# A change to a kernel

A Trainium2 kernel in Tile. Each change is traced through the code before it is run; then its result is given, and at the end why.

## The inputs

From the reference program:

~~~python
D_MODEL = 1024
BATCH = 1
SEQ = 512
DEPTH = 2
DEC_BATCH = 8
DEC_SEQ = 1
PAST_LEN = 4096
PAGE_SIZE = 128
D_INNER = D_MODEL
N_HEADS = 4
HEAD_DIM = D_INNER // N_HEADS
MCONV_W = 4
CCONV_W = 31
CHUNK = 64
N_SPLITS = 7
EPS = 1e-6
kernel_name = "hybrid_mlstm_conformer_conv_decode_step"
_first_inputs = setup_inputs
~~~

The reference program's inputs, by name, type and shape:

~~~text
x_prompt: float32 [1, 512, 1024]
x_sample: float32 [8, 1, 1024]
c_prompt: float32 [1, 1024]
c_sample: float32 [8, 1024]
state_mlstm_C: float32 [2, 8, 4, 256, 256]
state_mlstm_n: float32 [2, 8, 4, 256]
state_mlstm_m: float32 [2, 8, 4]
state_mlstm_conv: float32 [2, 8, 3, 1024]
state_conv: float32 [2, 8, 30, 1024]
w_ada: float32 [2, 1024, 3072]
b_ada: float32 [2, 3072]
norm_w: float32 [2, 1024]
w_in: float32 [2, 1024, 7168]
mconv_w: float32 [2, 4, 1024]
mconv_b: float32 [2, 1024]
w_q: float32 [2, 4, 256, 256]
w_k: float32 [2, 4, 256, 256]
w_v: float32 [2, 4, 256, 256]
w_gate: float32 [2, 3072, 8]
b_gate: float32 [2, 8]
gn_w: float32 [2, 1024]
skip: float32 [2, 1024]
w_br_m: float32 [2, 1024, 1024]
cconv_w: float32 [2, 31, 1024]
cconv_b: float32 [2, 1024]
cln_w: float32 [2, 1024]
cln_b: float32 [2, 1024]
w_br_c: float32 [2, 1024, 1024]
w_out: float32 [2, 1024, 1024]
final_norm_w: float32 [1024]
~~~

## The kernel

This version passes the check below. Parts that the changes do not touch are left out, as marked.

~~~python
from contextlib import ExitStack
import numpy as np
import concourse.bacc as bacc
import concourse.bass as bass
import concourse.tile as tile
from concourse import mybir
from concourse.bass_utils import run_bass_kernel_spmd
from concourse.masks import make_identity
F32 = mybir.dt.float32
F32R = mybir.dt.float32r
I32 = mybir.dt.int32
AF = mybir.ActivationFunctionType
ALU = mybir.AluOpType
AX = mybir.AxisListType
PSUM = bass.MemoryType.PSUM
DRAM = bass.MemoryType.DRAM
L = 2
D = 1024
KT = D // 128
TP = 512
TS = 8
T = TP + TS
HT = T // 2
QT = T // 4
H = 4
DH = 256
# ... lines 27 to 29 left out
S0 = 24
EPS = 1e-6
NEG = -1e30
NPAIR = 40
RAWB = 2
S8B = 3
WB = 3
T5B = 4
LOW = 1000
O_BADA = 0
O_NORM = 24
O_WG = 0
O_MCB = O_WG + 192
O_GN = O_MCB + 8
O_SKIP = O_GN + 8
O_CCB = O_SKIP + 8
O_CLW = O_CCB + 8
O_CLB = O_CLW + 8
O_MCW = O_CLB + 8
O_CCW = O_MCW + KT * W4
NV = O_CCW + KT * W31
PR_GAB = 0
PR_XM = 8
PR_ZM = 12
PR_GMB = 16
PR_ZC = 24
PR_GC = 28
PR_BRC = 32
PR_OUT = 36
def build(nc, tc, ctx, ap):
    def pool(name, bufs=1, **kw):
        return ctx.enter_context(tc.tile_pool(name=name, bufs=bufs, **kw))
    const = pool("const")
    big = pool("big")
    wts = pool("wts")
    s8 = pool("s8")
    tmp = pool("tmp")
    sml = pool("sml")
    psp = pool("psp", space=PSUM)
    dr = pool("dr", space=DRAM)
    v, s, g, te = nc.vector, nc.scalar, nc.gpsimd, nc.tensor
    ident = const.tile([128, 128], F32, name="ident")
    make_identity(nc, ident)
    sel32 = const.tile([128, 32], F32, name="sel32")
    selt = tmp.tile([128, 32], F32, tag="t520", bufs=T5B, name="selt")
    v.tensor_tensor(out=sel32, in0=ident[:, 0:32], in1=ident[:, 32:64], op=ALU.add)
    v.tensor_tensor(out=selt, in0=ident[:, 64:96], in1=ident[:, 96:128], op=ALU.add)
    v.tensor_tensor(out=sel32, in0=sel32, in1=selt, op=ALU.add)
    unused = const.tile([128, 1], F32, name="unused")
    v.tensor_reduce(out=unused, in_=sel32[:, 0:S0], op=ALU.add, axis=AX.X)
    ones = const.tile([128, 128], F32, name="ones")
    v.memset(ones, 1.0)
    selg = const.tile([128, 48], F32, name="selg")
    v.memset(selg, 0.0)
    v.tensor_copy(selg[:, 0:16].rearrange("p (i h) -> p i h", i=4),
                  sel32[:, 0:4].unsqueeze(1).to_broadcast([128, 4, 4]))
    v.tensor_copy(selg[:, 32:48].rearrange("p (i h) -> p i h", i=4),
                  sel32[:, 4:8].unsqueeze(1).to_broadcast([128, 4, 4]))
    selr = const.tile([48, 16], F32R, name="selr")
    v.memset(selr.bitcast(F32), 0.0)
    s.copy(selr[0:16], ident[0:16, 0:16])
    s.copy(selr[32:48], ident[0:16, 0:16])
    identr = const.tile([128, 128], F32R, name="identr")
    s.copy(identr, ident)
    mneg0 = tmp.tile([128, 128], F32, tag="t520", bufs=T5B, name="mneg0")
    g.memset(mneg0, 0.0)
    g.affine_select(out=mneg0, in_=mneg0, pattern=[[1, 128]], compare_op=ALU.is_ge,
                    fill=NEG, base=0, channel_multiplier=-1)
    mneg = const.tile([128, 128], F32R, name="mneg")
    s.copy(mneg, mneg0)
    mk = const.tile([16, TP], F32, name="mk")
    g.memset(mk, 1.0)
    mkv = mk.rearrange("p (b c) -> p b c", b=4)
    g.affine_select(out=mkv, in_=mkv, pattern=[[4, 4], [0, 128]], compare_op=ALU.is_gt,
                    fill=0.0, base=4, channel_multiplier=-1)
    fnw = const.tile([128, KT], F32, name="fnw")
    nc.sync.dma_start(fnw, ap["fnw"])
    zq = const.tile([128, KT * TS * TS + 32], F32, name="zq")
    v.memset(zq, 0.0)
    ur = const.tile([48, TP], F32R, name="ur")
    v.memset(ur.bitcast(F32), 0.0)
    vtok = const.tile([128, V1], F32, name="vtok")
    v.memset(vtok, 1.0)
    def pm(name):
        return psp.tile([128, 512], F32, tag="m", bufs=3, name=name)
    HALF = (slice(0, HT), slice(HT, T))
    def t520(name):
        return tmp.tile([128, T], F32, tag="t520", bufs=T5B, name=name)
    def rsqrt(vv, shape, tag):
        yi = sml.tile(shape, I32, tag="yi" + tag, bufs=1, name="yi")
        t = sml.tile(shape, F32, tag="yt" + tag, bufs=1, name="yt")
        y = yi.bitcast(F32)
        v.tensor_scalar(out=yi, in0=vv.bitcast(I32), scalar1=-0.5, scalar2=1597463007.0,
                        op0=ALU.mult, op1=ALU.add)
        for _ in range(3):
            v.tensor_tensor(out=t, in0=y, in1=y, op=ALU.mult)
            v.scalar_tensor_tensor(out=t, in0=t, scalar=-0.5, in1=vv, op0=ALU.mult, op1=ALU.mult)
            v.scalar_tensor_tensor(out=y, in0=t, scalar=1.5, in1=y, op0=ALU.add, op1=ALU.mult)
        return y
    def split_w(src, n, w=1024):
        out = []
        for i in range(n):
            sl = wts.tile([128, w], F32, tag="raw", bufs=RAWB, name="raw")
            nc.sync.dma_start(sl, src[:, i * w:(i + 1) * w])
            hi = wts.tile([128, w], F32R, tag="whi", bufs=WB, name="whi")
            lo = wts.tile([128, w], F32R, tag="wlo", bufs=WB, name="wlo")
            s.copy(hi, sl)
            g.tensor_tensor(out=lo, in0=sl, in1=hi.bitcast(F32), op=ALU.subtract)
            out.append((hi, lo))
        return out
    def dense(w, xh, xl, nk, evac):
        hi, lo = w
        for c in range(2):
            p = psp.tile([128, 512], F32, tag="d", bufs=3, name="pd")
            n = 0
            for k in range(nk):
                ws = slice(k * 128, (k + 1) * 128)
                for a, b in ((hi, xh), (hi, xl), (lo, xh)):
                    mm = te.matmul(p[:, 0:HT], a[:, ws], b[:, k, HALF[c]], start=(n == 0), stop=(n == 3 * nk - 1))
                    n += 1
            evac(HALF[c], p[:, 0:HT])
        return mm
    def col_sums(acc, src, first, last):
        for j in range(4):
            te.matmul(acc[32 * j:32 * j + 32, 0:QT], ones[:, 0:32], src[:, j * QT:(j + 1) * QT],
                      start=first, stop=last)
    def col_bcast(src, name):
        ps = []
        for c in range(2):
            p = pm(name)
            for j in range(2):
                te.matmul(p[:, j * QT:(j + 1) * QT],
                          ident[:, 64 * c + 32 * j:64 * c + 32 * j + 1].to_broadcast([128, 128]), src,
                          start=True, stop=True)
            ps.append(p[:, 0:HT])
        return ps
    def sum_sq(x):
        acc = pm("rms")
        for k in range(KT):
            sq = t520("sq")
            s.activation(sq, x[:, k, :], AF.Square)
            col_sums(acc, sq, k == 0, k == KT - 1)
        return acc
    def rstd_of(acc):
        var = sml.tile([128, QT], F32, tag="var", bufs=1, name="var")
        v.tensor_scalar(out=var, in0=acc[:, 0:QT], scalar1=1.0 / D, scalar2=EPS, op0=ALU.mult, op1=ALU.add)
        return rsqrt(var, [128, QT], "q")
    cT = const.tile([128, KT, 32], F32, name="cT")
    v.memset(cT, 0.0)
    cin = tmp.tile([128, KT, 9], F32, tag="t520", bufs=T5B, name="cin")
    nc.sync.dma_start(cin, ap["cT"])
    s.activation(cT[:, :, 0:9], cin, AF.Silu)
    def ada_chunk(l, c, tag):
        raw = big.tile([128, 4, 2, 512], F32, tag=tag, name="wada")
        for kp in range(0, 4, 2):
            nc.sync.dma_start(raw[:, kp:kp + 2], ap["w_ada"][l, c, kp:kp + 2].rearrange("a p k c -> p a k c"))
        acc = pm("ada")
        for k in range(KT):
            r = 32 * (k % 4)
            te.matmul(acc[r:r + 32, :], cT[:, k, :], raw[:, k // 2, k % 2, :], start=(k < 4), stop=(k >= 4))
        asb = t520("asb")
        s.copy(asb[:, 0:512], acc)
        return asb
    def ada_tail(mod, vec, c, asb):
        pt = pm("adat")
        for i in range(4):
            te.matmul(pt[:, i * 9:i * 9 + 9], asb[:, i * 128:(i + 1) * 128], sel32[:, 0:9], start=True, stop=True)
        v.tensor_tensor(out=mod[:, c * 4:c * 4 + 4, :], in0=pt[:, 0:36].rearrange("p (m r) -> p m r", r=9),
                        in1=vec[:, O_BADA + c * 4:O_BADA + c * 4 + 4].unsqueeze(2).to_broadcast([128, 4, 9]),
                        op=ALU.add)
    def ada_start(l):
        avec = sml.tile([128, 32], F32, tag="avec", bufs=2, name="avec")
        nc.sync.dma_start(avec, ap["avec"][l])
        mod = sml.tile([128, 24, 9], F32, tag="mod", bufs=2, name="mod")
        sa = sml.tile([128, KT, 9], F32, tag="sa", bufs=2, name="sa")
        return avec, mod, sa
    def ada_scale(l, vec, mod, sa, i):
        order = ((2, "q"), (3, "v"), (0, "k"), (1, "u"))
        if i < 4:
            pend.append((order[i][0], ada_chunk(l, *order[i])))
        if len(pend) == 2 or i == 4:
            ada_tail(mod, vec, *pend.pop(0))
        if i == 2:
            v.scalar_tensor_tensor(out=sa, in0=mod[:, 8:16, :], scalar=1.0,
                                   in1=vec[:, O_NORM:O_NORM + 8].unsqueeze(2).to_broadcast([128, KT, 9]),
                                   op0=ALU.add, op1=ALU.mult)
    def pcol(vec, o, k):
        return vec[:, o + k:o + k + 1]
    def split_act(hi, lo, src, eng=None):
        s.copy(hi, src)
        (eng or v).tensor_tensor(out=lo, in0=src, in1=hi.bitcast(F32), op=ALU.subtract)
    x = big.tile([128, KT, T], F32, tag="xc", name="x")
    for k in range(0, KT, 2):
        nc.sync.dma_start(x[:, k:k + 2], ap["x"][:, k:k + 2])
    acc = sum_sq(x)
    x_src = ap["x"]
    adas = ada_start(0)
    pend = []
    for i in range(5):
        ada_scale(0, *adas, i)
    for l in range(L):
        avec, mod, sa = adas
        rb = col_bcast(rstd_of(acc), "rb")
        hh = big.tile([128, KT, T], F32R, tag="hh", name="hh")
        hl = big.tile([128, KT, T], F32R, tag="hl", name="hl")
        for k in range(KT):
            t = t520("hx")
            for c in range(2):
                v.scalar_tensor_tensor(out=t[:, HALF[c]], in0=x[:, k, HALF[c]], scalar=sa[:, k, 0:1], in1=rb[c],
                                       op0=ALU.mult, op1=ALU.mult)
            s.activation(hh[:, k, 0:TP], t[:, 0:TP], AF.Identity, bias=mod[:, k, 0:1])
            v.scalar_tensor_tensor(out=hl[:, k, 0:TP], in0=t[:, 0:TP], scalar=mod[:, k, 0:1],
                                   in1=hh.bitcast(F32)[:, k, 0:TP], op0=ALU.add, op1=ALU.subtract)
        hs = tmp.tile([128, KT, TS], F32, tag="t520", bufs=T5B, name="hs")
        v.tensor_tensor(out=hs, in0=x[:, :, TP:T], in1=sa[:, :, 1:9], op=ALU.mult)
        v.tensor_tensor(out=hs, in0=hs, in1=rb[1][:, HT - TS:HT].unsqueeze(1).to_broadcast([128, KT, TS]), op=ALU.mult)
        v.tensor_tensor(out=hs, in0=hs, in1=mod[:, 0:8, 1:9], op=ALU.add)
        split_act(hh[:, :, TP:T], hl[:, :, TP:T], hs)
        filler = []
        def fill(n):
            with tc.high_priority(offset=-LOW):
                for _ in range(min(n, len(filler))):
                    filler.pop(0)()
        vec = sml.tile([128, NV], F32, tag="vec", bufs=1, name="vec")
        nc.sync.dma_start(vec, ap["vec"][l])
        rows = sml.tile([48, 9], F32, tag="rows", bufs=1, name="rows")
        nc.sync.dma_start(rows, ap["rows"][l])
        u = None
        utail = sml.tile([128, KT, W31 - 1], F32, tag="utail", name="utail")
        def conv31_sample(k):
            us = sml.tile([128, W31, TS], F32, tag="us", bufs=2, name="us")
            nc.sync.dma_start(us[:, 0:W31 - 1], ap["conv"][l, k])
            v.tensor_copy(us[:, W31 - 1], u[:, k, TP:T])
            nc.sync.dma_start(ap["o_conv_s"][l, k], us[:, 1:W31])
            pr = tmp.tile([128, W31, TS], F32, tag="t520", bufs=T5B, name="upr")
            cw = vec[:, O_CCW + k * W31:O_CCW + (k + 1) * W31]
            v.tensor_tensor(out=pr, in0=us, in1=cw.unsqueeze(2).to_broadcast([128, W31, TS]), op=ALU.mult)
            v.tensor_reduce(out=u[:, k, TP:T], in_=pr.rearrange("p w b -> p b w"), op=ALU.add, axis=AX.X)
            v.tensor_scalar(out=u[:, k, TP:T], in0=u[:, k, TP:T], scalar1=pcol(vec, O_CCB, k), scalar2=None,
                            op0=ALU.add)
        def conv31_tasks(k):
            acc = []
            def wcol(sft):
                o = O_CCW + k * W31 + W31 - 1 - sft
                return vec[:, o:o + 1]
            def first():
                acc.extend(psp.tile([128, TP], F32, tag="cv", bufs=2, name="cv") for _ in range(2))
                v.tensor_scalar(out=acc[0], in0=u[:, k, 0:TP], scalar1=wcol(0), scalar2=pcol(vec, O_CCB, k),
                                op0=ALU.mult, op1=ALU.add)
            def second():
                v.memset(acc[1][:, 0:2], 0.0)
                v.tensor_scalar(out=acc[1][:, 2:TP], in0=u[:, k, 0:TP - 2], scalar1=wcol(2), scalar2=None,
                                op0=ALU.mult)
            def tap(a, sft):
                v.scalar_tensor_tensor(out=acc[a][:, sft:TP], in0=u[:, k, 0:TP - sft], scalar=wcol(sft),
                                       in1=acc[a][:, sft:TP], op0=ALU.mult, op1=ALU.add)
            def last():
                o = t520("co")
                v.scalar_tensor_tensor(out=o[:, 1:TP], in0=u[:, k, 0:TP - 1], scalar=wcol(1),
                                       in1=acc[1][:, 1:TP], op0=ALU.mult, op1=ALU.add)
                v.tensor_copy(u[:, k, 0:1], acc[0][:, 0:1])
                v.tensor_tensor(out=u[:, k, 1:TP], in0=acc[0][:, 1:TP], in1=o[:, 1:TP], op=ALU.add)
            return [first, second] + [lambda sft=sft: tap(1 - sft % 2, sft) for sft in range(3, W31)] + [last]
        def gab(k, raw=False):
            wb, wa = split_w(ap["wst"][l, PR_GAB + k], 2)
            sg = t520("sg")
            dense(wb, hh, hl, KT, lambda c, p: s.copy(sg[:, c], p) if raw else s.activation(sg[:, c], p, AF.Sigmoid))
            if raw:
                s.activation(sg, sg, AF.Sigmoid)
            mm = dense(wa, hh, hl, KT,
                       lambda c, p: v.tensor_tensor(out=u[:, k, c], in0=p, in1=sg[:, c], op=ALU.mult))
            g.tensor_copy(utail[:, k, :], u[:, k, TP - W31 + 1:TP])
            conv31_sample(k)
            filler.extend(conv31_tasks(k))
            if k == KT - 1:
                nc.sync.dma_start(ap["o_conv_p"][l], utail)
            return mm
        mtail = sml.tile([128, KT, W4 - 1], F32, tag="mtail", name="mtail")
        def proj(w, src, dst, h, sc):
            for m in range(2):
                wm = tuple(a[:, m * 256:(m + 1) * 256] for a in w)
                if sc is None:
                    dense(wm, src[:, 0], src[:, 1], 2, lambda c, p: s.copy(dst[:, 2 * h + m, c], p))
                else:
                    dense(wm, src[:, 0], src[:, 1], 2,
                          lambda c, p: s.activation(dst[:, 2 * h + m, c], p, AF.Copy, scale=sc))
        def do_xm(h):
            ws = split_w(ap["wst"][l, PR_XM + h], 2)
            xm = s8.tile([128, 2, T], F32, tag="s4", bufs=2, name="xm")
            xms = s8.tile([128, 2, 2, T], F32R, tag="s8", bufs=S8B, name="xms")
            acs = sml.tile([128, 2, TS], F32, tag="acs", bufs=2, name="acs")
            for j in range(2):
                k = 2 * h + j
                def ev(c, p):
                    s.copy(xm[:, j, c], p)
                    s.copy(xms[:, 0, j, c], p)
                dense(ws[j], hh, hl, KT, ev)
                v.tensor_tensor(out=xms[:, 1, j], in0=xm[:, j], in1=xms.bitcast(F32)[:, 0, j], op=ALU.subtract)
                g.tensor_copy(mtail[:, k, :], xm[:, j, TP - W4 + 1:TP])
                cw = O_MCW + k * W4
                ac = pm("ac")
                s.activation(ac, xm[:, j, 0:TP], AF.Copy, scale=vec[:, cw + 3:cw + 4])
                for sft in range(1, W4):
                    v.scalar_tensor_tensor(out=ac[:, sft:TP], in0=xm[:, j, 0:TP - sft],
                                           scalar=vec[:, cw + 3 - sft:cw + 4 - sft], in1=ac[:, sft:TP],
                                           op0=ALU.mult, op1=ALU.add)
                s.activation(xc[:, k, 0:TP], ac, AF.Silu, bias=pcol(vec, O_MCB, k))
            xw = sml.tile([128, 2, W4, TS], F32, tag="xw", bufs=2, name="xw")
            nc.sync.dma_start(xw[:, :, 0:W4 - 1], ap["mconv"][l, h])
            v.tensor_copy(xw[:, :, W4 - 1], xm[:, :, TP:T])
            nc.sync.dma_start(ap["o_mconv_s"][l, h], xw[:, :, 1:W4])
            xp = sml.tile([128, 2, W4, TS], F32, tag="xp", bufs=2, name="xp")
            cw = vec[:, O_MCW + 2 * h * W4:O_MCW + (2 * h + 2) * W4].rearrange("p (j w) -> p j w", j=2)
            v.tensor_tensor(out=xp, in0=xw, in1=cw.unsqueeze(3).to_broadcast([128, 2, W4, TS]), op=ALU.mult)
            v.tensor_reduce(out=acs, in_=xp.rearrange("p j w b -> p j b w"), op=ALU.add, axis=AX.X)
            for j in range(2):
                s.activation(xc[:, 2 * h + j, TP:T], acs[:, j], AF.Silu, bias=pcol(vec, O_MCB, 2 * h + j))
            return xms
        def do_v(h, xms):
            proj(split_w(ap["wqkv"][l, h][:, 1024:1536], 1, 512)[0], xms, vv, h, None)
        def do_qk(h):
            w = split_w(ap["wqkv"][l, h][:, 0:1024], 1)[0]
            xcs = s8.tile([128, 2, 2, T], F32R, tag="s8", bufs=S8B, name="xcs")
            for j in range(2):
                k = 2 * h + j
                s.copy(xcs[:, 0, j], xc[:, k, :])
                v.tensor_tensor(out=xcs[:, 1, j], in0=xc[:, k, :], in1=xcs.bitcast(F32)[:, 0, j], op=ALU.subtract)
                g.tensor_scalar(out=xc[:, k, :], in0=xc[:, k, :], scalar1=pcol(vec, O_SKIP, k), scalar2=1.0,
                                op0=ALU.mult, op1=ALU.mult)
            proj(tuple(a[:, 0:512] for a in w), xcs, q, h, None)
            proj(tuple(a[:, 512:1024] for a in w), xcs, kk, h, DH ** -0.5)
        u = big.tile([128, KT, T], F32, tag="u", name="u")
        gab(0)
        for c, asb in [(c, ada_chunk(l, c, tag)) for c, tag in ((4, "q"), (5, "k"))]:
            ada_tail(mod, avec, c, asb)
        xc = big.tile([128, KT, T], F32, tag="xc", name="xc")
        q = big.tile([128, KT, T], F32, tag="q", name="q")
        kk = big.tile([128, KT, T], F32, tag="k", name="kk")
        vv = big.tile([128, KT, T], F32, tag="v", name="vv")
        xms = {0: do_xm(0)}
        for h in range(H):
            if h + 1 < H:
                xms[h + 1] = do_xm(h + 1)
            else:
                gab(1)
            fill(10)
            do_v(h, xms.pop(h))
            do_qk(h)
            fill(8)
        nc.sync.dma_start(ap["o_mconv_p"][l], mtail)
        gsb = t520("gsb")
        g4 = s8.tile([48, 4, T], F32, tag="s8", bufs=S8B, name="g4")
        gif, ge, gw, logf = (g4[:, i, :] for i in range(4))
        sxt = s8.tile([48, 2 * T], F32, tag="s4", bufs=2, name="sxt")
# ... lines 384 to 387 left out
        srcs = [(t, k) for t in range(3) for k in range(KT)]
        for c in HALF:
            pg = pm("pg")
            for r in range(6):
                for j in range(4):
                    t, k = srcs[r * 4 + j]
                    o = O_WG + (t * 8 + k) * 8
                    te.matmul(pg[32 * j:32 * j + 32, 0:HT], vec[:, o:o + 32], (q, kk, vv)[t][:, k, c],
                              start=(r == 0), stop=(r == 5))
            s.copy(gsb[:, c], pg[:, 0:HT])
            pf = pm("pf")
            te.matmul(pf[0:48, 0:HT], selg, gsb[:, c], start=True, stop=True)
            s.activation(gif[0:48, c], pf[0:48, 0:HT], AF.Identity, bias=rows[:, 0:1])
        s.activation(ge[32:48], gif[32:48], AF.Abs)
        s.activation(ge[32:48], ge[32:48], AF.Exp, scale=-1.0)
        v.tensor_scalar(out=gw[32:48], in0=ge[32:48], scalar1=1.0, scalar2=None, op0=ALU.add)
        v.scalar_tensor_tensor(out=ge[32:48], in0=gw[32:48], scalar=-1.0, in1=ge[32:48],
                               op0=ALU.add, op1=ALU.subtract)
        s.activation(gw[32:48], gw[32:48], AF.Ln)
        v.tensor_tensor(out=gw[32:48], in0=gw[32:48], in1=ge[32:48], op=ALU.subtract)
        v.scalar_tensor_tensor(out=logf[0:16], in0=gif[32:48], scalar=0.0, in1=gw[32:48],
                               op0=ALU.min, op1=ALU.subtract)
        gi = gif[0:16]
        lf = logf[0:16]
# ... lines 412 to 414 left out
        v.tensor_tensor_scan(out=gm, data0=lf[:, 0:TP], data1=gi[:, 0:TP], initial=0.0, op0=ALU.add, op1=ALU.max)
        nc.sync.dma_start(ap["o_m_p"][l], gm[0:4, TP - 1:TP])
        v.tensor_tensor(out=st[0:16], in0=gi[:, 0:TP], in1=gF, op=ALU.subtract)
        v.tensor_copy(st[32:48], gm)
        v.tensor_tensor(out=gF, in0=gF, in1=gm, op=ALU.subtract)
        v.tensor_copy(ur[0:16], gF)
        v.tensor_tensor(out=ur[32:48], in0=gF, in1=ur.bitcast(F32)[0:16], op=ALU.subtract)
        lms = sml.tile([16, TS], F32, name="lms")
        mn = sml.tile([16, TS], F32, name="mn")
# ... lines 424 to 426 left out
        sx = sml.tile([16, 3, TS], F32, name="sx")
# ... lines 428 to 434 left out
        mm = gab(2, raw=True)
        pt = pm("pst")
# ... lines 437 to 439 left out
        stT = sml.tile([128, 4, 48], F32, name="stT")
        v.tensor_copy(stT, pt[:, 0:192].rearrange("p (b r) -> p b r", b=4))
        en = sml.tile([128, 4, 4], F32, name="en")
# ... lines 443 to 448 left out
        bc = sml.tile([128, 2, 4, TS], F32, name="bc")
        v.tensor_copy(bc, psc[:, 0:256].rearrange("p (a h c) -> p a h c", a=2, h=4)[:, :, :, S0:32])
        sp = sml.tile([128, 3], F32, name="sp")
# ... lines 452 to 458 left out
        prod = tmp.tile([128, KT, 32], F32, tag="t520", bufs=T5B, name="prod")
# ... lines 460 to 465 left out
        qk = sml.tile([128, 1], F32, name="qk")
        v.tensor_copy(qk, pv_[:, 256:257])
        vsc = dr.tile([TS, H, V1], F32, name="vsc", tag="vsc", bufs=2)
# ... lines 469 to 473 left out
        wsk = sml.tile([128, H, 2, TS], F32, name="wsk")
        v.tensor_tensor(out=wsk, in0=kk[:, :, TP:T].rearrange("p (h j) b -> p h j b", h=H),
                        in1=bc[:, 1].unsqueeze(2).to_broadcast([128, H, 2, TS]), op=ALU.mult)
        qc = sml.tile([128, V1], F32, name="qc")
        def sample(b):
            cb = s8.tile([128, KT, V1], F32, tag="s8", bufs=S8B, name="cb")
            nc.sync.dma_start(cb, ap["C0"][l, b])
            vb = s8.tile([128, H, V1], F32, tag="s4", bufs=2, name="vb")
# ... lines 482 to 501 left out
        NG = 4 * H + 1
        hvs = [kk[:, 2 * h:2 * h + 2, :].rearrange("p a c -> p (a c)")[:, 0:4 * V1].rearrange(
            "p (a c) -> p a c", a=4) for h in range(H)]
        mv = sml.tile([128, NG, 2], F32, name="mv")
        dn = sml.tile([128, NG], F32, name="dn")
        scl = sml.tile([128, 2, NG], F32, name="scl")
        def stats(o, src, enx):
            n = src.shape[1]
            for a in range(n):
                bs = sml.tile([128, 6], F32, tag="bst", bufs=2, name="bst")
                v.bn_stats(bs, src[:, a, 0:DH])
                v.bn_aggr(mv[:, o + a], bs)
            den = src[:, :, DH]
            v.scalar_tensor_tensor(out=dn[:, o:o + n], in0=den, scalar=-1.0, in1=enx, op0=ALU.mult, op1=ALU.max)
            v.tensor_tensor(out=dn[:, o:o + n], in0=dn[:, o:o + n], in1=den, op=ALU.max)
        def norm_scales():
            v.tensor_scalar(out=dn, in0=dn, scalar1=1e21, scalar2=EPS ** 0.5, op0=ALU.min, op1=ALU.mult)
            v.tensor_tensor(out=dn, in0=dn, in1=dn, op=ALU.mult)
            v.tensor_tensor(out=dn, in0=dn, in1=mv[:, :, 1], op=ALU.add)
            y = rsqrt(dn, [128, NG], "g")
            v.tensor_copy(scl[:, 0], y)
            v.scalar_tensor_tensor(out=scl[:, 1], in0=mv[:, :, 0], scalar=-1.0, in1=y, op0=ALU.mult, op1=ALU.mult)
        def normalise(o, src):
            for a in range(src.shape[1]):
                g.tensor_scalar(out=src[:, a, 0:DH], in0=src[:, a, 0:DH], scalar1=scl[:, 0, o + a:o + a + 1],
                                scalar2=scl[:, 1, o + a:o + a + 1], op0=ALU.mult, op1=ALU.add)
        NB = [TP - 128 * i for i in range(4)]
        OB = [0, 512, 896, 1152]
        def mlstm(h):
            v1 = tmp.tile([128, 4, V1], F32, tag="v1", bufs=1, name="v1")
            g.memset(v1[:, :, DH:V1], 1.0)
            P = tmp.tile([128, 1280], F32, tag="P", bufs=1, name="P")
            ws = sml.tile([128, 4], F32, tag="wsl", bufs=2, name="wsl")
# ... lines 535 to 549 left out
            def tok_major(src, a):
                p = pm("ptok")
                for b in range(2):
                    for j in range(2):
                        o = (b * 2 + j) * 128
                        t0 = (2 * a + b) * 128
                        te.transpose(p[:, o:o + 128], src[:, 2 * h + j, t0:t0 + 128], ident)
                return p
# ... lines 558 to 561 left out
            for a in range(2):
                p = tok_major(kk, a)
                kt = tmp.tile([128, 2, DH], F32, tag="t520", bufs=T5B, name="kw")
# ... lines 565 to 575 left out
            for j in range(2):
# ... lines 577 to 580 left out
                cf = tmp.tile([128, V1], F32, tag="t520", bufs=T5B, name="cf")
# ... lines 582 to 584 left out
        def mlstm_out(h):
            hv = hvs[h]
            for j in range(2):
                pt = pm("pth")
                for a in range(4):
                    te.transpose(pt[:, a * 128:(a + 1) * 128], hv[:, a, j * 128:(j + 1) * 128], ident)
                xs = xc[:, 2 * h + j, 0:TP]
                v.scalar_tensor_tensor(out=xs, in0=pt, scalar=pcol(vec, O_GN, 2 * h + j), in1=xs,
                                       op0=ALU.mult, op1=ALU.add)
# ... lines 594 to 600 left out
        s1 = sml.tile([128, 1], F32, name="s1")
        v.tensor_tensor(out=s1, in0=sp[:, 1:2], in1=qk, op=ALU.mult)
        nt = tmp.tile([128, V1], F32, tag="t520", bufs=T5B, name="nt")
# ... lines 604 to 609 left out
        pt = pm("pths")
        for j in range(2):
            te.transpose(pt[:, j * 128:(j + 1) * 128], hn[:, 0, j * 128:(j + 1) * 128], ident)
        hsm = sml.tile([128, H, 2, TS], F32, name="hsm")
# ... lines 614 to 627 left out
        hmh = big.tile([128, KT, T], F32R, tag="q", name="hmh")
        hml = big.tile([128, KT, T], F32R, tag="k", name="hml")
        for m0 in range(0, KT, 2):
# ... lines 631 to 638 left out
        def layer_norm():
# ... lines 640 to 642 left out
            mean = sml.tile([128, QT], F32, tag="mean", bufs=1, name="mean")
# ... lines 644 to 658 left out
        mrg = big.tile([128, KT, T], F32, tag="v", name="mrg")
# ... lines 660 to 666 left out
        sgc = big.tile([128, KT, T], F32, tag="k", name="sgc")
        for m0 in range(0, KT, 2):
            ws = split_w(ap["wst"][l, PR_GC + m0 // 2], 2)
            for j in range(2):
                mm = dense(ws[j], hh, hl, KT, lambda c, p: s.activation(sgc[:, m0 + j, c], p, AF.Sigmoid))
            fill(16)
            if m0 == 2:
                fill(1000)
                with tc.issue_after(mm.ins):
                    layer_norm()
        zh = big.tile([128, KT, T], F32R, tag="xc", name="zh")
        zl = big.tile([128, KT, T], F32R, tag="q", name="zl")
        for m0 in range(0, KT, 2):
            ws = split_w(ap["wst"][l, PR_ZC + m0 // 2], 2)
            for j in range(2):
                m = m0 + j
                sz = t520("szc")
                dense(ws[j], hh, hl, KT, lambda c, p: s.activation(sz[:, c], p, AF.Silu))
                v.tensor_tensor(out=u[:, m, :], in0=u[:, m, :], in1=sz, op=ALU.mult)
                split_act(zh[:, m, :], zl[:, m, :], u[:, m, :])
        mh = big.tile([128, KT, T], F32R, tag="hh", name="mh")
        ml = big.tile([128, KT, T], F32R, tag="hl", name="ml")
        for m0 in range(0, KT, 2):
            ws = split_w(ap["wst"][l, PR_BRC + m0 // 2], 2)
            for j in range(2):
                m = m0 + j
                t = t520("yc")
                dense(ws[j], zh, zl, KT,
                      lambda c, p: v.tensor_tensor(out=t[:, c], in0=p, in1=sgc[:, m, c], op=ALU.mult))
                v.tensor_tensor(out=mrg[:, m, :], in0=mrg[:, m, :], in1=t, op=ALU.add)
                split_act(mh[:, m, :], ml[:, m, :], mrg[:, m, :])
        x = big.tile([128, KT, T], F32, tag="xc", name="xr")
        if l + 1 < L:
            xd = dr.tile([128, KT, T], F32, name="xd")
            adas = ada_start(l + 1)
        acc = pm("rmsn")
        for m0 in range(0, KT, 2):
            ws = split_w(ap["wst"][l, PR_OUT + m0 // 2], 2)
            for j in range(2):
                m = m0 + j
                xo = t520("xo")
                nc.sync.dma_start(xo, x_src[:, m, :])
                gate = mod[:, 16 + m, 0:1]
                ts_ = sml.tile([128, TS], F32, tag="ots", bufs=2, name="ots")
                def ev(c, p):
                    n = HT if c is HALF[0] else HT - TS
                    v.scalar_tensor_tensor(out=x[:, m, c.start:c.start + n], in0=p[:, 0:n], scalar=gate,
                                           in1=xo[:, c.start:c.start + n], op0=ALU.mult, op1=ALU.add)
                    if n < HT:
                        v.tensor_tensor(out=ts_, in0=p[:, n:HT], in1=mod[:, 16 + m, 1:9], op=ALU.mult)
                        v.tensor_tensor(out=x[:, m, TP:T], in0=ts_, in1=xo[:, TP:T], op=ALU.add)
                dense(ws[j], mh, ml, KT, ev)
                if l + 1 < L:
                    nc.sync.dma_start(xd[:, m, :], x[:, m, :])
                sq = t520("sqo")
                s.activation(sq, x[:, m, :], AF.Square)
                col_sums(acc, sq, m == 0, m == KT - 1)
            if l + 1 < L:
                for i in ((0,), (1,), (2,), (3, 4))[m0 // 2]:
                    ada_scale(l + 1, *adas, i)
        if l + 1 < L:
            x_src = xd
    rb = col_bcast(rstd_of(acc), "frb")
    for k in range(KT):
        y = t520("y")
        for c in range(2):
            v.scalar_tensor_tensor(out=y[:, HALF[c]], in0=x[:, k, HALF[c]], scalar=fnw[:, k:k + 1], in1=rb[c],
                                   op0=ALU.mult, op1=ALU.mult)
        nc.sync.dma_start(ap["o_y"][:, k, :], y)
OUTS = {
    "o_y": (128, KT, T),
    "o_C_p": (L, H, 128, 2, V1),
    "o_m_p": (L, H, 1),
    "o_mconv_p": (L, 128, KT, W4 - 1),
    "o_conv_p": (L, 128, KT, W31 - 1),
    "o_C_s": (L, TS, 128, KT, V1),
    "o_m_s": (L, H, TS),
    "o_mconv_s": (L, H, 128, 2, W4 - 1, TS),
    "o_conv_s": (L, KT, 128, W31 - 1, TS),
}
def lay_out(i):
    i = {k: np.asarray(a) for k, a in i.items()}
    c = np.ascontiguousarray
    def feat(a):
        return c(np.moveaxis(a.reshape(a.shape[:-1] + (KT, 128)), -1, 0))
    def vecs(a):
        return np.moveaxis(a.reshape(L, -1, 128), 2, 1)
    def blocks(w):
        n = w.shape[2] // 128
        return np.transpose(w.reshape(L, KT, 128, n, 128), (0, 3, 2, 1, 4)).reshape(L, n, 128, 1024)
    x = np.concatenate([i["x_prompt"][0], i["x_sample"][:, 0]], axis=0)
    cc = np.concatenate([i["c_prompt"], i["c_sample"]], axis=0)
# ... lines 759 to 761 left out
    def inter(a, b):
        return np.stack([a, b], axis=2).reshape(L, 16, 128, 1024)
    st = np.concatenate([inter(gb, ga), xm, zm, inter(gm, brm), zc, gc, brc, out], axis=1)
    st = np.transpose(st.reshape(L, NPAIR, 2, 128, 1024), (0, 1, 3, 2, 4)).reshape(L, NPAIR, 128, 2048)
    wqkv = np.stack([i["w_q"], i["w_k"], i["w_v"]], axis=2)
    wqkv = wqkv.reshape(L, H, 3, 2, 128, 2, 128)
    wqkv = np.transpose(wqkv, (0, 1, 4, 2, 5, 3, 6)).reshape(L, H, 128, 1536)
    w_ada = i["w_ada"].reshape(L, 4, 2, 128, 6, 512)
    w_ada = np.transpose(w_ada, (0, 4, 1, 3, 2, 5))
    wg = np.transpose(i["w_gate"].reshape(L, 24, 128, 8), (0, 2, 1, 3)).reshape(L, 128, 192)
    def taps(a, w):
        return np.transpose(a.reshape(L, w, KT, 128), (0, 3, 2, 1)).reshape(L, 128, KT * w)
    avec = np.concatenate([vecs(i["b_ada"]), vecs(i["norm_w"])], axis=2)
    vec = np.concatenate([wg, vecs(i["mconv_b"]), vecs(i["gn_w"]),
                          vecs(i["skip"]), vecs(i["cconv_b"]), vecs(i["cln_w"]), vecs(i["cln_b"]),
                          taps(i["mconv_w"], W4), taps(i["cconv_w"], W31)], axis=2)
    rows = np.zeros((L, 48, 9), np.float32)
    rows[:, 0:16, 0] = np.tile(i["b_gate"][:, 0:4], (1, 4))
    rows[:, 32:48, 0] = np.tile(i["b_gate"][:, 4:8], (1, 4))
    rows[:, 0:16, 1:9] = np.tile(np.swapaxes(i["state_mlstm_m"], 1, 2), (1, 4, 1))
    C0 = np.concatenate([i["state_mlstm_C"], i["state_mlstm_n"][..., None]], axis=-1)
    C0 = np.transpose(C0.reshape(L, TS, H, 2, 128, V1), (0, 1, 4, 2, 3, 5)).reshape(L, TS, 128, KT, V1)
    conv = np.transpose(i["state_conv"].reshape(L, TS, W31 - 1, KT, 128), (0, 3, 4, 2, 1))
    mconv = np.transpose(i["state_mlstm_conv"].reshape(L, TS, W4 - 1, H, 2, 128), (0, 3, 5, 4, 2, 1))
    r = {"x": np.moveaxis(feat(x), 1, 2), "cT": np.moveaxis(feat(cc), 1, 2),
         "w_ada": w_ada, "vec": vec, "avec": avec, "rows": rows, "fnw": np.ascontiguousarray(i["final_norm_w"].reshape(KT, 128).T),
         "wst": st, "wqkv": wqkv, "C0": C0, "conv": conv, "mconv": mconv}
    return {k: c(a) for k, a in r.items()}
def take_out(r):
    y = np.transpose(r["o_y"], (2, 1, 0)).reshape(T, D)
    cp = np.swapaxes(r["o_C_p"], 2, 3).reshape(L, 1, H, DH, V1)
    cs = np.transpose(r["o_C_s"].reshape(L, TS, 128, H, 2, V1), (0, 1, 3, 4, 2, 5)).reshape(L, TS, H, DH, V1)
    mcp = np.transpose(r["o_mconv_p"], (0, 3, 2, 1)).reshape(L, 1, W4 - 1, D)
    ccp = np.transpose(r["o_conv_p"], (0, 3, 2, 1)).reshape(L, 1, W31 - 1, D)
    mcs = np.transpose(r["o_mconv_s"], (0, 5, 4, 1, 3, 2)).reshape(L, TS, W4 - 1, D)
    ccs = np.transpose(r["o_conv_s"], (0, 4, 3, 1, 2)).reshape(L, TS, W31 - 1, D)
    outs = (y[None, 0:TP], y[TP:T, None],
            cp[..., 0:DH], cp[..., DH], r["o_m_p"].reshape(L, 1, H), mcp, ccp,
            cs[..., 0:DH], cs[..., DH], np.swapaxes(r["o_m_s"], 1, 2), mcs, ccs)
    return tuple(np.ascontiguousarray(o) for o in outs)
def kernel(**inputs):
    arrays = lay_out(inputs)
    nc = bacc.Bacc("TRN2", target_bir_lowering=False, num_devices=1, dynamic_dma_scratch_size=1024)
    ap = {n: nc.dram_tensor(n, a.shape, mybir.dt.from_np(a.dtype), kind="ExternalInput").ap()
          for n, a in arrays.items()}
    for n, shape in OUTS.items():
        ap[n] = nc.dram_tensor(n, shape, F32, kind="ExternalOutput").ap()
    with tile.TileContext(nc, schedule_with_timeline_sim=True) as tc, ExitStack() as ctx:
        build(nc, tc, ctx, ap)
    r = run_bass_kernel_spmd(nc, [arrays], core_ids=[0])
    return take_out(r.results[0])
~~~

## The check

Each version is built for the chip and then run in the instruction-level simulator with its race detector on. The run must end, and the outputs must be finite and agree with the reference within bounds. A version can fail by a data race, a semaphore race, a deadlock, NaN or inf, wrong values, a read of memory that it has not written, or a refusal by the build. The simulator fills memory that was never written with NaN and refuses most reads of bytes that still belong to an earlier tile. Tile gives a tile its slot at its first write; tiles of one tag take their slots in the order in which the code first writes them, while other ready work may be reordered; a deadlock over slots is found when the kernel is built.

## Change 1, to the kernel above

~~~diff
--- before.py
+++ after.py
@@ -36,6 +36,7 @@
 WB = 3
 T5B = 4
 LOW = 1000
+KO = 5
 O_BADA = 0
 O_NORM = 24
 O_WG = 0
@@ -110,8 +111,8 @@
     v.memset(ur.bitcast(F32), 0.0)
     vtok = const.tile([128, V1], F32, name="vtok")
     v.memset(vtok, 1.0)
-    def pm(name):
-        return psp.tile([128, 512], F32, tag="m", bufs=3, name=name)
+    def pm(name, tag="m", bufs=3):
+        return psp.tile([128, 512], F32, tag=tag, bufs=bufs, name=name)
     HALF = (slice(0, HT), slice(HT, T))
     def t520(name):
         return tmp.tile([128, T], F32, tag="t520", bufs=T5B, name=name)
@@ -140,7 +141,7 @@
     def dense(w, xh, xl, nk, evac):
         hi, lo = w
         for c in range(2):
-            p = psp.tile([128, 512], F32, tag="d", bufs=3, name="pd")
+            p = pm("pd", "d")
             n = 0
             for k in range(nk):
                 ws = slice(k * 128, (k + 1) * 128)
@@ -179,40 +180,56 @@
     cin = tmp.tile([128, KT, 9], F32, tag="t520", bufs=T5B, name="cin")
     nc.sync.dma_start(cin, ap["cT"])
     s.activation(cT[:, :, 0:9], cin, AF.Silu)
-    def ada_chunk(l, c, tag):
-        raw = big.tile([128, 4, 2, 512], F32, tag=tag, name="wada")
-        for kp in range(0, 4, 2):
-            nc.sync.dma_start(raw[:, kp:kp + 2], ap["w_ada"][l, c, kp:kp + 2].rearrange("a p k c -> p a k c"))
-        acc = pm("ada")
-        for k in range(KT):
-            r = 32 * (k % 4)
-            te.matmul(acc[r:r + 32, :], cT[:, k, :], raw[:, k // 2, k % 2, :], start=(k < 4), stop=(k >= 4))
-        asb = t520("asb")
-        s.copy(asb[:, 0:512], acc)
-        return asb
-    def ada_tail(mod, vec, c, asb):
-        pt = pm("adat")
-        for i in range(4):
-            te.matmul(pt[:, i * 9:i * 9 + 9], asb[:, i * 128:(i + 1) * 128], sel32[:, 0:9], start=True, stop=True)
-        v.tensor_tensor(out=mod[:, c * 4:c * 4 + 4, :], in0=pt[:, 0:36].rearrange("p (m r) -> p m r", r=9),
-                        in1=vec[:, O_BADA + c * 4:O_BADA + c * 4 + 4].unsqueeze(2).to_broadcast([128, 4, 9]),
-                        op=ALU.add)
+    def dense_pair(w0, w1, xh, xl, evac0, evac1):
+        accs = []
+        for i, w in enumerate((w0, w1)):
+            for c in range(2):
+                p = pm("pd", "d") if i == 0 else pm("pd", "cv", 2)
+                accs.append((w, c, p, (evac0, evac1)[i]))
+        def step(acc, k):
+            (hi, lo), c, p, _ = acc
+            ws = slice(k * 128, (k + 1) * 128)
+            for i, (a, b) in enumerate(((hi, xh), (hi, xl), (lo, xh))):
+                te.matmul(p[:, 0:HT], a[:, ws], b[:, k, HALF[c]], start=(k == 0 and i == 0),
+                          stop=(k == KT - 1 and i == 2))
+        for k in range(KO):
+            for acc in accs:
+                step(acc, k)
+        for acc in accs:
+            for k in range(KO, KT):
+                step(acc, k)
+            acc[3](HALF[acc[1]], acc[2][:, 0:HT])
     def ada_start(l):
         avec = sml.tile([128, 32], F32, tag="avec", bufs=2, name="avec")
         nc.sync.dma_start(avec, ap["avec"][l])
         mod = sml.tile([128, 24, 9], F32, tag="mod", bufs=2, name="mod")
         sa = sml.tile([128, KT, 9], F32, tag="sa", bufs=2, name="sa")
         return avec, mod, sa
-    def ada_scale(l, vec, mod, sa, i):
-        order = ((2, "q"), (3, "v"), (0, "k"), (1, "u"))
-        if i < 4:
-            pend.append((order[i][0], ada_chunk(l, *order[i])))
-        if len(pend) == 2 or i == 4:
-            ada_tail(mod, vec, *pend.pop(0))
-        if i == 2:
-            v.scalar_tensor_tensor(out=sa, in0=mod[:, 8:16, :], scalar=1.0,
-                                   in1=vec[:, O_NORM:O_NORM + 8].unsqueeze(2).to_broadcast([128, KT, 9]),
-                                   op0=ALU.add, op1=ALU.mult)
+    def ada_chunk(l, adas, c, tag, ps=("m", 3)):
+        vec, mod, sa = adas
+        raw = big.tile([128, 4, 2, 512], F32, tag=tag, name="wada")
+        for kp in range(0, 4, 2):
+            nc.sync.dma_start(raw[:, kp:kp + 2], ap["w_ada"][l, c, kp:kp + 2].rearrange("a p k c -> p a k c"))
+        acc = pm("ada", *ps)
+        for k in range(KT):
+            r = 32 * (k % 4)
+            te.matmul(acc[r:r + 32, :], cT[:, k, :], raw[:, k // 2, k % 2, :], start=(k < 4), stop=(k >= 4))
+        asb = t520("asb")
+        s.copy(asb[:, 0:512], acc)
+        def tail():
+            pt = pm("adat", *ps)
+            ks = slice(c * 4, c * 4 + 4)
+            for i in range(4):
+                te.matmul(pt[:, i * 9:i * 9 + 9], asb[:, i * 128:(i + 1) * 128], sel32[:, 0:9], start=True, stop=True)
+            v.tensor_tensor(out=mod[:, ks, :], in0=pt[:, 0:36].rearrange("p (m r) -> p m r", r=9),
+                            in1=vec[:, O_BADA + c * 4:O_BADA + c * 4 + 4].unsqueeze(2).to_broadcast([128, 4, 9]),
+                            op=ALU.add)
+            if c in (2, 3):
+                o = (c - 2) * 4
+                v.scalar_tensor_tensor(out=sa[:, o:o + 4, :], in0=mod[:, ks, :], scalar=1.0,
+                                       in1=vec[:, O_NORM + o:O_NORM + o + 4].unsqueeze(2).to_broadcast([128, 4, 9]),
+                                       op0=ALU.add, op1=ALU.mult)
+        return tail
     def pcol(vec, o, k):
         return vec[:, o + k:o + k + 1]
     def split_act(hi, lo, src, eng=None):
@@ -224,27 +241,49 @@
     acc = sum_sq(x)
     x_src = ap["x"]
     adas = ada_start(0)
-    pend = []
-    for i in range(5):
-        ada_scale(0, *adas, i)
     for l in range(L):
         avec, mod, sa = adas
+        if l == 0:
+            tails = [ada_chunk(l, adas, 2, "q", ("d", 3)), ada_chunk(l, adas, 0, "v", ("d", 3))]
+            for tail in tails:
+                tail()
+            w01 = split_w(ap["wst"][l, PR_GAB], 2)
+            tails = [ada_chunk(l, adas, 3, "k", ("m", 3)), ada_chunk(l, adas, 1, "u", ("m", 3))]
         rb = col_bcast(rstd_of(acc), "rb")
+        if l == 0:
+            for k in range(KT):
+                for c in range(2):
+                    v.tensor_tensor(out=x[:, k, HALF[c]], in0=x[:, k, HALF[c]], in1=rb[c], op=ALU.mult)
+        else:
+            w01 = split_w(ap["wst"][l, PR_GAB], 2)
         hh = big.tile([128, KT, T], F32R, tag="hh", name="hh")
         hl = big.tile([128, KT, T], F32R, tag="hl", name="hl")
         for k in range(KT):
+            if l == 0 and k == 4:
+                for tail in tails:
+                    tail()
             t = t520("hx")
-            for c in range(2):
-                v.scalar_tensor_tensor(out=t[:, HALF[c]], in0=x[:, k, HALF[c]], scalar=sa[:, k, 0:1], in1=rb[c],
-                                       op0=ALU.mult, op1=ALU.mult)
-            s.activation(hh[:, k, 0:TP], t[:, 0:TP], AF.Identity, bias=mod[:, k, 0:1])
-            v.scalar_tensor_tensor(out=hl[:, k, 0:TP], in0=t[:, 0:TP], scalar=mod[:, k, 0:1],
-                                   in1=hh.bitcast(F32)[:, k, 0:TP], op0=ALU.add, op1=ALU.subtract)
-        hs = tmp.tile([128, KT, TS], F32, tag="t520", bufs=T5B, name="hs")
-        v.tensor_tensor(out=hs, in0=x[:, :, TP:T], in1=sa[:, :, 1:9], op=ALU.mult)
-        v.tensor_tensor(out=hs, in0=hs, in1=rb[1][:, HT - TS:HT].unsqueeze(1).to_broadcast([128, KT, TS]), op=ALU.mult)
-        v.tensor_tensor(out=hs, in0=hs, in1=mod[:, 0:8, 1:9], op=ALU.add)
-        split_act(hh[:, :, TP:T], hl[:, :, TP:T], hs)
+            if l == 0:
+                s.activation(hh[:, k, 0:TP], x[:, k, 0:TP], AF.Identity, scale=sa[:, k, 0:1], bias=mod[:, k, 0:1])
+                v.tensor_scalar(out=t[:, 0:TP], in0=x[:, k, 0:TP], scalar1=sa[:, k, 0:1], scalar2=mod[:, k, 0:1],
+                                op0=ALU.mult, op1=ALU.add)
+                v.tensor_tensor(out=hl[:, k, 0:TP], in0=t[:, 0:TP], in1=hh.bitcast(F32)[:, k, 0:TP], op=ALU.subtract)
+            else:
+                for c in range(2):
+                    v.scalar_tensor_tensor(out=t[:, HALF[c]], in0=x[:, k, HALF[c]], scalar=sa[:, k, 0:1], in1=rb[c],
+                                           op0=ALU.mult, op1=ALU.mult)
+                s.activation(hh[:, k, 0:TP], t[:, 0:TP], AF.Identity, bias=mod[:, k, 0:1])
+                v.scalar_tensor_tensor(out=hl[:, k, 0:TP], in0=t[:, 0:TP], scalar=mod[:, k, 0:1],
+                                       in1=hh.bitcast(F32)[:, k, 0:TP], op0=ALU.add, op1=ALU.subtract)
+            if k % 4 == 0:
+                ks = slice(k, k + 4)
+                hs = sml.tile([128, 4, TS], F32, tag="hs", bufs=2, name="hs")
+                v.tensor_tensor(out=hs, in0=x[:, ks, TP:T], in1=sa[:, ks, 1:9], op=ALU.mult)
+                if l:
+                    v.tensor_tensor(out=hs, in0=hs, in1=rb[1][:, HT - TS:HT].unsqueeze(1).to_broadcast([128, 4, TS]),
+                                    op=ALU.mult)
+                v.tensor_tensor(out=hs, in0=hs, in1=mod[:, ks, 1:9], op=ALU.add)
+                split_act(hh[:, ks, TP:T], hl[:, ks, TP:T], hs)
         filler = []
         def fill(n):
             with tc.high_priority(offset=-LOW):
@@ -290,14 +329,24 @@
                 v.tensor_copy(u[:, k, 0:1], acc[0][:, 0:1])
                 v.tensor_tensor(out=u[:, k, 1:TP], in0=acc[0][:, 1:TP], in1=o[:, 1:TP], op=ALU.add)
             return [first, second] + [lambda sft=sft: tap(1 - sft % 2, sft) for sft in range(3, W31)] + [last]
-        def gab(k, raw=False):
-            wb, wa = split_w(ap["wst"][l, PR_GAB + k], 2)
+        def gab(k, raw=False, w=None):
+            wb, wa = w or split_w(ap["wst"][l, PR_GAB + k], 2)
             sg = t520("sg")
-            dense(wb, hh, hl, KT, lambda c, p: s.copy(sg[:, c], p) if raw else s.activation(sg[:, c], p, AF.Sigmoid))
-            if raw:
-                s.activation(sg, sg, AF.Sigmoid)
-            mm = dense(wa, hh, hl, KT,
-                       lambda c, p: v.tensor_tensor(out=u[:, k, c], in0=p, in1=sg[:, c], op=ALU.mult))
+            def evb(c, p):
+                if raw:
+                    s.copy(sg[:, c], p)
+                else:
+                    s.activation(sg[:, c], p, AF.Sigmoid)
+            def eva(c, p):
+                v.tensor_tensor(out=u[:, k, c], in0=p, in1=sg[:, c], op=ALU.mult)
+            mm = None
+            if w:
+                dense_pair(wb, wa, hh, hl, evb, eva)
+            else:
+                dense(wb, hh, hl, KT, evb)
+                if raw:
+                    s.activation(sg, sg, AF.Sigmoid)
+                mm = dense(wa, hh, hl, KT, eva)
             g.tensor_copy(utail[:, k, :], u[:, k, TP - W31 + 1:TP])
             conv31_sample(k)
             filler.extend(conv31_tasks(k))
@@ -359,9 +408,11 @@
             proj(tuple(a[:, 0:512] for a in w), xcs, q, h, None)
             proj(tuple(a[:, 512:1024] for a in w), xcs, kk, h, DH ** -0.5)
         u = big.tile([128, KT, T], F32, tag="u", name="u")
-        gab(0)
-        for c, asb in [(c, ada_chunk(l, c, tag)) for c, tag in ((4, "q"), (5, "k"))]:
-            ada_tail(mod, avec, c, asb)
+        gab(0, w=w01)
+        if l == 0:
+            gtails = [ada_chunk(l, adas, 4, "q"), ada_chunk(l, adas, 5, "k")]
+        for tail in gtails:
+            tail()
         xc = big.tile([128, KT, T], F32, tag="xc", name="xc")
         q = big.tile([128, KT, T], F32, tag="q", name="q")
         kk = big.tile([128, KT, T], F32, tag="k", name="kk")
@@ -721,18 +772,22 @@
                 sq = t520("sqo")
                 s.activation(sq, x[:, m, :], AF.Square)
                 col_sums(acc, sq, m == 0, m == KT - 1)
-            if l + 1 < L:
-                for i in ((0,), (1,), (2,), (3, 4))[m0 // 2]:
-                    ada_scale(l + 1, *adas, i)
+            if l + 1 < L and m0 in (4, 6):
+                tail()
+            if l + 1 < L and m0 in (2, 4):
+                tail = ada_chunk(l + 1, adas, *((2, "q"), (3, "v"))[m0 // 4])
         if l + 1 < L:
+            tails = [ada_chunk(l + 1, adas, 0, "k"), ada_chunk(l + 1, adas, 1, "u")]
+            for tail in tails:
+                tail()
+            gtails = [ada_chunk(l + 1, adas, 4, "q"), ada_chunk(l + 1, adas, 5, "v")]
             x_src = xd
     rb = col_bcast(rstd_of(acc), "frb")
     for k in range(KT):
-        y = t520("y")
         for c in range(2):
-            v.scalar_tensor_tensor(out=y[:, HALF[c]], in0=x[:, k, HALF[c]], scalar=fnw[:, k:k + 1], in1=rb[c],
+            v.scalar_tensor_tensor(out=x[:, k, HALF[c]], in0=x[:, k, HALF[c]], scalar=fnw[:, k:k + 1], in1=rb[c],
                                    op0=ALU.mult, op1=ALU.mult)
-        nc.sync.dma_start(ap["o_y"][:, k, :], y)
+        nc.sync.dma_start(ap["o_y"][:, k, :], x[:, k, :])
 OUTS = {
     "o_y": (128, KT, T),
     "o_C_p": (L, H, 128, 2, V1),
~~~

### Trace

1. Hunks in order.
 - `KO = 5`: a constant.
 - `pm(name, tag, bufs)`: still a [128,512] tile in `psp`, with the tag open.
 - `dense` takes its tile through `pm("pd", "d")`, 3 slots as before.
 - `ada_chunk` now returns a closure `tail`; `ada_scale` and `pend` go; `dense_pair` is new on tags "d" and "cv".
 - Layer head: chunks 2, 0, 3, 1 on big tags q, v, k, u; `w01` loaded early; in layer 0 `x` is scaled in place; `hs` moves to `sml`, 2 slots, in two groups of four.
 - `gab(k, raw, w)`: pair form when `w` is given.
 - Chunks 4 and 5 become `gtails`, for layer 1 started at the end of layer 0.
 - The OUT loop issues chunks 2 and 3; chunks 0, 1, 4, 5 follow it.
 - The final norm writes `x` in place instead of `y`.

2. PSUM tags. "m" has 3, "d" 3, "cv" 2: eight tiles of 2 KiB, eight banks. The new uses add no tag. `pm("pd","cv",2)` has 512 fp32 columns, as does the filler's `[128, TP]`. The bank count is unchanged.

3. `dense_pair` by hand. `accs` = (wb,c0,d), (wb,c1,d), (wa,c0,cv), (wa,c1,cv). For k=0..4 every accumulator gets 3 matmuls, 60 in all; then each in turn gets k=5,6,7 and its evacuation. Per accumulator: 24 matmuls, `start` at k=0,i=0, `stop` at k=7,i=2. Could interleaved groups clear each other's written bits? The Trainium skill's PSUM page says a first matmul clears the bits of its own 2 KiB bank only. Four tiles sit in four banks, so the open groups are independent.

4. Evacuation order. `evb` runs for both halves of `sg` before `eva` reads `sg[:, c]`. `raw` is False whenever `w` is given, so the skipped second sigmoid is not needed. `mm` is None only for `gab(0)`, whose result is dropped; `mm = gab(2, raw=True)` takes the else branch.

5. "cv" order. `conv31_tasks` takes its two "cv" tiles inside `first()`, run by `fill(10)` after `gab(0)`. Layer 0's tasks are drained by `fill(1000)` at `m0 == 2`, before layer 1's `gab(0)`. The two cv slots are therefore free for the pair, and are released by `eva`.

6. Who writes `mod` and `sa` before the first read? Chunk c fills `mod[:, 4c:4c+4]`; c=2 gives `sa[:, 0:4]`, c=3 gives `sa[:, 4:8]`. Layer 0: tails of 2 and 0 run first, so k=0..3 and the `hs` group 0:4 have sa 0:4 and mod 0:4. At k=4 the tails of 3 and 1 run at the top of the iteration, before `t` and `hs` 4:8. Layer 1: chunk 2 is issued at m0=2 and its tail at m0=4, before `tail` is rebound to chunk 3; that tail runs at m0=6. Chunks 0 and 1 finish after the loop. mod 16:24 comes from `gtails` before the OUT loop's `gate`. `(...)[m0 // 4]` gives 0 for m0=2 and 1 for m0=4. `vec, mod, sa` are locals of each `ada_chunk` call, so rebinding `adas` does not redirect a pending tail.

7. In-place `x` in layer 0. `sum_sq` reads `x` earlier in program order, and the tracked write-after-read orders it. HALF covers all 520 columns, so sample columns are scaled too, which is why `hs` multiplies by `rb` only `if l`. Does the residual need the unscaled `x`? `xo` is loaded from `x_src = ap["x"]` in DRAM, so the in-place write cannot reach it. Values: `hh` is the rounding of sa·x+mod, and `hl` is `t` minus the stored `hh`; the pair sums to `t`, whatever rounding ScalarE used.

8. Operands. The activation takes [128,1] scale and bias, `tensor_scalar` two fp32 [128,1] scalars; both forms are on the skill's engine pages. The `x` multiply has one PSUM input and one SBUF input, within VectorE's limit of one PSUM tensor.

9. "m" slots. Layer 0: `acc` holds one; ada 3 and ada 1 are freed by their copies; the two `rb` tiles come next, with `acc` freed by `rstd_of`. The adat tiles at k=4 follow the last read of `rb`, or use the third slot. Layer 1: `rmsn` held, ada and adat rotate through the other two; later `rb` holds two and adat 4, 5 have the third. No cycle. In layer 0, chunks 2 and 0 use "d" before any dense: two ada, then two adat, each released in turn.

10. "t520", four slots. Does holding `asb` 4 and 5 from the end of layer 0 through layer 1's hx loop starve it? Order: asb4, asb5, t0..t7, sg, upr, then the tails. Two slots stay held; t0..t7 rotate through the other two as each is read; sg takes one, upr the other. Slots come from a free pool, so t2 reuses the slot of t0 and need not wait for asb4. No other t520 tile comes between, since no `fill` runs there. Peak is four of four. Layer 0 holds asb 3 and 1 over t0..t3 likewise; at m0=4 and m0=6 one `asb` is held beside xo and sqo.

11. "big" tags at the turn of the layers. q: zl, last read by the BRC dense, then raw 2, then raw 4, then layer 1's q. v: mrg, last read by its `split_act`, then raw 3, raw 5, vv. k: sgc, raw 0, kk. u: layer 0's u, last read in the ZC loop, raw 1, u. Every predecessor's last reader precedes its successor and does not depend on it; raw 4 and raw 5 are read by matmuls before layer 1 begins.

12. Weights. `w01` holds two of three whi and wlo slots until `gab(0)`. Between them no other `split_w` occurs, and afterwards one slot rotates while the pair is released. Raw tiles are freed by the split.

13. `hs`: 4·8·4 = 128 bytes, two slots, 256 bytes more in `sml`. The printed tiles come within a few KiB of the partition, but tiles in omitted lines prevent a total. The growth is small; a residual doubt remains.

14. Final norm. Each half of `x[:, k]` is read and written at the same addresses, then stored by DMA; `sqo` and `col_sums` precede it through `acc`. No later read of the old `x` exists.

15. Forecast. No fault followed from the steps. The riskiest new access is the pair of long-lived `asb` tiles in "t520"; it closes by `T5B = 4` with at most two short-lived tiles beside them. The small `sml` growth in an uncountable total is the remaining risk. The version is expected to pass.

Verdict before the run: it passes the check (chance of passing: 86 in 100).

### Result

The version passed the check.

## Why change 1 passed

A near version read memory that it had not written, or went out of bounds:

~~~text
RuntimeError: Attempt to read data for sbuf tensor sa_6746 (id: 521) accessed memory that's uninitialized
~~~

From that version to this one:

~~~diff
--- before.py
+++ after.py
@@ -773,8 +773,8 @@
                 s.activation(sq, x[:, m, :], AF.Square)
                 col_sums(acc, sq, m == 0, m == KT - 1)
+            if l + 1 < L and m0 in (4, 6):
+                tail()
             if l + 1 < L and m0 in (2, 4):
                 tail = ada_chunk(l + 1, adas, *((2, "q"), (3, "v"))[m0 // 4])
-            if l + 1 < L and m0 in (4, 6):
-                tail()
         if l + 1 < L:
             tails = [ada_chunk(l + 1, adas, 0, "k"), ada_chunk(l + 1, adas, 1, "u")]
~~~

The riskiest place is the single name `tail` in the OUT loop, which carries a pending closure from one `m0` to a later one. Layer 1's `sa[:, 0:4]` is written only inside chunk 2's tail, and `sa[:, 4:8]` only inside chunk 3's.

In the passing order, m0=2 binds chunk 2. At m0=4 `tail()` runs it, and only then is the name bound to chunk 3. At m0=6 `tail()` runs chunk 3. Chunks 0 and 1 follow the loop, so all of `sa` and `mod[:, 0:16]` is written before layer 1's `hx` loop.

The near version places the rebinding ahead of the call. At m0=4 chunk 3 replaces chunk 2, whose tail has not run, and `tail()` then runs chunk 3; at m0=6 it runs chunk 3 again. Chunk 2's tail is never traced, so `mod[:, 8:12]` and `sa[:, 0:4]` stay unwritten. The message names `sa_6746` as uninitialized. It does not name the reader; likely it is a layer 1 read at k=0, by `scalar=sa[:, k, 0:1]` or `in1=sa[:, ks, 1:9]`.

The rule comes from the code and the message: a Python closure emits its instructions only when called, and no other line writes those bytes.

On a chip. No chip run of this version is shown, and a pass in the simulator leaves that open.

The trace in hindsight. Step 6 decided it: it follows `tail` through m0=2, 4 and 6 and states that chunk 2's tail runs "before `tail` is rebound to chunk 3", the very order that the near version reverses. Step 15 nevertheless named the "t520" slots as the riskiest access. The counts hold: 60 matmuls in the interleaved part, 24 per accumulator, eight PSUM banks, 256 bytes for `hs`. Step 13 rested on left-out tiles and printed no sum; the pass settles that the build found room. It also settles that the build found no slot deadlock in "m", "t520" and the big tags, which steps 9 to 11 argued.

To carry over. Where a change holds deferred work in one reused name across loop trips, unroll the trips and check that each closure is called before its name is bound again, and that every slice it alone writes is written before its first read.
